# A change to a kernel

A Trainium2 kernel in Tile. Each change is traced through the code before it is run; then its result is given, and at the end why.

## The inputs

From the reference program:

~~~python
D_MODEL = 1024
BATCH = 1
SEQ = 1024
DEPTH = 1
MIX_WIDTH = 2 * D_MODEL
SSD_WIDTH = MIX_WIDTH // 2
SSD_HEAD_DIM = 64
SSD_HEADS = SSD_WIDTH // SSD_HEAD_DIM
SSD_GROUPS = 2
SSD_HEADS_PER_GROUP = SSD_HEADS // SSD_GROUPS
SSD_STATE = 128
SSD_CONV = 4
SSD_CHUNK = 128
SSD_CONV_DIM = SSD_WIDTH + 2 * SSD_GROUPS * SSD_STATE
HGRN_WIDTH = MIX_WIDTH // 4
HGRN_HEAD_DIM = 128
HGRN_HEADS = HGRN_WIDTH // HGRN_HEAD_DIM
HGRN_CHUNK = 64
S5_WIDTH = MIX_WIDTH - SSD_WIDTH - HGRN_WIDTH
S5_GROUP_SIZE = 16
S5_GROUPS = S5_WIDTH // S5_GROUP_SIZE
S5_STATE = 64
S5_MIN_NEG = 1e-4
IN_COLS = SSD_WIDTH + SSD_CONV_DIM + SSD_HEADS + 4 * HGRN_WIDTH + 2 * S5_WIDTH
EPS = 1e-6
kernel_name = "hybrid_ssd_hgrn2_s5_parallel_heads"
_first_inputs = setup_inputs
_narrow_inputs = setup_inputs
~~~

The reference program's inputs, by name, type and shape:

~~~text
x: float32 [1, 1024, 1024]
pre_norm_w: float32 [1, 1024]
post_norm_w: float32 [1, 1024]
w_in: float32 [1, 1024, 5648]
w_out: float32 [1, 2048, 1024]
ssd_conv_w: float32 [1, 4, 1536]
ssd_conv_b: float32 [1, 1536]
ssd_dt_bias: float32 [1, 16]
ssd_a_log: float32 [1, 16]
ssd_d: float32 [1, 16]
ssd_norm_w: float32 [1, 1024]
hgrn_lower_bounds: float32 [1, 512]
hgrn_norm_w: float32 [1, 512]
s5_lambda_re: float32 [1, 32, 64]
s5_lambda_im: float32 [1, 32, 64]
s5_log_step: float32 [1, 32]
s5_b_re: float32 [1, 32, 64, 16]
s5_b_im: float32 [1, 32, 64, 16]
s5_c_re: float32 [1, 32, 16, 64]
s5_c_im: float32 [1, 32, 16, 64]
s5_d: float32 [1, 512]
s5_glu_w: float32 [1, 512, 1024]
s5_glu_b: float32 [1, 1024]
s5_norm_w: float32 [1, 512]
~~~

## The kernel

This version passes the check below. Parts that the changes do not touch are left out, as marked.

~~~python
from contextlib import ExitStack
import concourse.bass as bass
import concourse.tile as tile
from concourse import mybir
from concourse._compat import with_exitstack
F32 = mybir.dt.float32
F32R = mybir.dt.float32r
I32 = mybir.dt.int32
U8 = mybir.dt.uint8
AF = mybir.ActivationFunctionType
ALU = mybir.AluOpType
DRAM = bass.MemoryType.DRAM
PSUM = bass.MemoryType.PSUM
P = 128
D = 1024
L = 1024
KD = D // P
NCH = L // P
EPS = 1e-6
NEG = -3.0e38
Z0, X0, Q0, F0, I0, G0, U0, S0 = 0, 8, 20, 24, 28, 32, 36, 40
HALF = 512
@with_exitstack
def trunk(ctx: ExitStack, tc: tile.TileContext, a: dict, out: bass.AP, dbg=None):
    nc = tc.nc
    V, A, G, T = nc.vector, nc.scalar, nc.gpsimd, nc.tensor
    WQ = nc.scalar
    cst = ctx.enter_context(tc.tile_pool(name="cst", bufs=1))
    sml = ctx.enter_context(tc.tile_pool(name="sml", bufs=2))
    arena = ctx.enter_context(tc.tile_pool(name="arena", bufs=1))
    psum = ctx.enter_context(tc.tile_pool(name="psum", bufs=1, space=PSUM))
    dr = ctx.enter_context(tc.tile_pool(name="dr", bufs=1, space=DRAM))
    pools, home = {}, {}
    def stock(kind, n, cols, dt, pool=arena, tag=None):
        pools.setdefault(kind, [])
        for i in range(n):
            nm = f"{tag or kind}{i}"
            t = pool.tile([P, cols], dt, tag=nm, name=nm)
            home[t.tensor.name] = (kind, t)
            pools[kind].append(t)
# ... lines 41 to 44 left out
    stock("h", NHLF, HALF, F32)
    def get(kind):
        return pools[kind].pop(0)
    def free(*ts_):
        for t in ts_:
            kind, t0 = home[t.tensor.name]
            pools[kind].append(t0)
    phase = ExitStack()
    stock("m", NM, L, F32, phase.enter_context(tc.tile_pool(name="early", bufs=1)))
    banks = {"p": [psum.tile([P, HALF], F32, tag=f"p{i}", name=f"p{i}") for i in range(NPJ)],
             "c": [psum.tile([P, HALF], F32, tag=f"c{i}", name=f"c{i}") for i in range(8 - NPJ)]}
    def ring(kind):
        t = banks[kind].pop(0)
        banks[kind].append(t)
        return t
    def slot():
        return get("m")
    def half():
        return get("h")
    def bank():
        return ring("c")
    def tt(eng, o, x, y, op):
        eng.tensor_tensor(out=o, in0=x, in1=y, op=op)
    def mul(eng, o, x, y):
        eng.tensor_tensor(out=o, in0=x, in1=y, op=ALU.mult)
    def add(eng, o, x, y):
        eng.tensor_tensor(out=o, in0=x, in1=y, op=ALU.add)
    def sub(eng, o, x, y):
        eng.tensor_tensor(out=o, in0=x, in1=y, op=ALU.subtract)
    def ts(eng, o, x, s1, op0, s2=None, op1=None):
        if s2 is None:
            eng.tensor_scalar(out=o, in0=x, scalar1=s1, scalar2=None, op0=op0)
        else:
            eng.tensor_scalar(out=o, in0=x, scalar1=s1, scalar2=s2, op0=op0, op1=op1)
    def stt(o, x, s, y, op0, op1):
        V.scalar_tensor_tensor(out=o, in0=x, scalar=s, in1=y, op0=op0, op1=op1)
    def act(o, x, f, **kw):
        A.activation(out=o, in_=x, func=f, **kw)
    def split(x, hi, lo, eng=None):
        act(hi, x, AF.Copy)
        sub(eng or G, lo, x, hi.bitcast(F32))
    def mm3(o, lh, ll, rh, rl, start, stop):
        T.matmul(o, lh, rh, start=start, stop=False)
        T.matmul(o, lh, rl, start=False, stop=False)
        T.matmul(o, ll, rh, start=False, stop=stop)
    def load_const(name, shape, dt=F32, src=None):
        t = cst.tile(shape, dt, tag=name, name=name)
        nc.sync.dma_start(t, a[name] if src is None else src)
        return t
    def rsqrt(o, v, n, width):
        yt, wt, zt = half(), half(), half()
        y, w, z = yt[:, :n], wt[:, :n], zt[:, :n]
        ts(V, w, v, 1.0 / width, ALU.mult, EPS, ALU.add)
        act(y, w, AF.Abs_reciprocal_sqrt)
        mul(G, z, y, y)
        stt(z, z, -0.5, w, ALU.mult, ALU.mult)
        stt(o, z, 1.5, y, ALU.add, ALU.mult)
        free(yt, wt, zt)
    def c3(x, c=4):
        return x.rearrange("p (c l) -> p c l", c=c)
    def tp3(x):
        return x.rearrange("p (j c) -> p c j", j=8)
    HS = [slice(0, HALF), slice(HALF, L)]
    with tc.high_priority(offset=2 * PRI):
        prew = load_const("pre_w", [P, KD])
    ones = cst.tile([P, P], F32, tag="ones", name="ones")
    V.memset(ones, 1.0)
    warm = cst.tile([P, 1], F32, tag="warm", name="warm")
    A.copy(warm, ones[:, 0:1])
    rsb = cst.tile([P, L], F32, tag="rsb", name="rsb")
    hh, hl, xs = [], [], []
    def begin(ms):
        wr = [get("w") for m in ms]
        for w, m in zip(wr, ms):
            WQ.dma_start(w[:, HS[0]], a["w_in"][m][:, HS[0]])
        for k in range(KD):
            xs.append(slot())
            if k == 0:
                for n in range(2):
                    nc.sync.dma_start(xs[k][:, HS[n]], a["xT"][k][:, HS[n]])
            else:
                nc.sync.dma_start(xs[k], a["xT"][k])
            if k == 3:
# ... lines 128 to 172 left out
    lmask = cst.tile([P, 6, 64], U8, tag="lmask", name="lmask")
    lm = slot()
    nc.sync.dma_start(lm[:, 0:6 * 64], a["lmask"])
    V.tensor_copy(out=lmask.rearrange("p v l -> p (v l)"), in_=lm[:, 0:6 * 64])
    free(lm)
    pmask = load_const("pmask", [P, 2, 64])
    cmask = load_const("cmask", [P, P])
    lbr = load_const("lb", [P, 4])
    def weights(src):
        wr = get("w")
        with tc.high_priority(offset=PRI):
            WQ.dma_start(wr, src)
        out_ = []
        for hf in range(2):
            wh, wl = get("v"), get("v")
            with tc.high_priority(offset=PRI):
                split(wr[:, HS[hf]], wh, wl)
            out_.append((wh, wl))
        free(wr)
        return out_
# ... lines 193 to 205 left out
    def proj_tile(m, kind="m"):
        t = get(kind)
        project(m, lambda ps, n: mul(V, t[:, HS[n]], ps, rsb[:, HS[n]]))
        return t
    def proj_perm(m, kind="x"):
        t = get(kind)
        project(m, lambda ps, n: mul(V, tp3(t)[:, n * 64:(n + 1) * 64, :], ps.rearrange("p (c j) -> p c j", j=8),
                                     rsb[:, HS[n]].rearrange("p (c j) -> p c j", j=8)))
        return t
    def scratch(name, shape):
        return dr.tile(shape, F32, name=name)
# ... lines 217 to 223 left out
    kx_d = [scratch(f"kx{b}", [15 * 16, P]) for b in range(4)]
# ... lines 225 to 227 left out
    ym_d = scratch("ym_d", [NCH, P, D])
    def stage_u(b):
        t = proj_perm(U0 + b)
        nc.sync.dma_start(us_d[b], t.rearrange("p (j c) -> p j c", j=8))
        free(t)
    def stage_g(b):
        t = proj_tile(G0 + b, "x")
        act(t, t, AF.Silu)
        nc.sync.dma_start(gs_d[:, :, b, :].rearrange("c p l -> p c l"), c3(t, NCH))
        free(t)
    def stage_gt(b):
        t = proj_tile(S0 + b, "x")
        act(t, t, AF.Silu)
        nc.sync.dma_start(gt_d[b], t)
        free(t)
    def stage_z(b):
        t = proj_tile(Z0 + b, "x")
        act(t, t, AF.Silu)
        nc.sync.dma_start(zc_d[:, :, b, :].rearrange("c p l -> p c l"), c3(t, NCH))
        free(t)
    cw = load_const("conv_w", [P, 12, 4])
    cb = load_const("conv_b", [P, 12])
    def stage_xbc(i):
        x = proj_tile(X0 + i, "x")
        y = get("x")
        act(y, x, AF.Identity, scale=cw[:, i, 3:4], bias=cb[:, i:i + 1])
        for s in range(1, 4):
            stt(y[:, s:], x[:, :L - s], cw[:, i, 3 - s:4 - s], y[:, s:], ALU.mult, ALU.add)
        act(y, y, AF.Silu)
        nc.sync.dma_start(xc_d[:, :, i, :].rearrange("c p l -> p c l"), c3(y, NCH))
        if dbg is not None:
            nc.sync.dma_start(dbg["xc"][i], y)
        free(x, y)
    lbt = cst.tile([P, 4], F32, tag="lbt", name="lbt")
    lbm = cst.tile([P, 4], F32, tag="lbm", name="lbm")
    sub(V, lbt, lbr, lbr)
    act(lbt, lbt, AF.Exp)
    V.reciprocal(out=lbm, in_=lbt)
    mul(V, lbm, lbt, lbm)
    sub(V, lbt, lbm, lbm)
    ts(V, lbm, lbt, -1.0, ALU.mult, 1.0, ALU.add)
    def value(hd):
        t = proj_tile(I0 + hd)
        v = slot()
        for hf in range(2):
            ps = bank()
            for c in range(4):
                i = hf * 4 + c
                T.transpose(ps[:, c * P:(c + 1) * P], t[:, i * P:(i + 1) * P], ident)
            A.copy(v[:, HS[hf]], ps)
        free(t)
        return c3(v, NCH)
    def hgrn_prep(hd, f, q):
        k = slot()
        act(k, f, AF.Sigmoid, scale=-1.0)
        act(f, f, AF.Sigmoid)
        ts(V, f, f, lbm[:, hd:hd + 1], ALU.mult, lbt[:, hd:hd + 1], ALU.add)
        ts(V, k, k, lbm[:, hd:hd + 1], ALU.mult)
        act(q, q, AF.Silu)
        return f, k, q
    def hgrn_core(hd, f, k, q, v):
        qp, at, tots = slot(), slot(), slot()
        mul(V, qp, q, f)
        def halves(x, h):
            return x.rearrange("p (n t h) -> p n t h", t=2, h=h)
        def product(qq, evac):
            for hf in range(2):
                ps = bank()
                for c in range(4):
                    s = slice((hf * 4 + c) * P, (hf * 4 + c + 1) * P)
                    T.matmul(ps[:, c * P:(c + 1) * P], k[:, s], qq[:, s], start=True, stop=True)
                evac(ps, at[:, HS[hf]])
        def own(t):
            def f(ps, o):
                c2 = [x.rearrange("p (c n t) -> p c n t", c=4, t=2)[:, :, :, t] for x in (o, ps)]
                mul(V, *c2, pmask[:, t:t + 1].to_broadcast([P, 4, 64]))
            return f
        def across(lvl, h):
            def f(ps, o):
                out_ = o.rearrange("p (c n t h) -> p c n t h", c=4, t=2, h=h)[:, :, :, 1, :]
                if h == 2:
                    data = ps.rearrange("p (c n h t) -> p c n h t", c=4, t=2, h=h)[:, :, :, :, 0]
                else:
                    data = ps.rearrange("p (c n t h) -> p c n t h", c=4, t=2, h=h)[:, :, :, 1, :]
                m = lmask[:, lvl].rearrange("p (n h) -> p n h", h=h)
                V.copy_predicated(out=out_, mask=m.unsqueeze(1).to_broadcast([P, 4, 64 // h, h]), data=data)
            return f
        product(q, own(0))
        tot, off, lvl = f, 0, 0
# ... lines 317 to 321 left out
                def both(ps, o):
                    own(1)(ps, o)
                    across(0, 2)(ps, o)
# ... lines 325 to 337 left out
        kt = slot()
# ... lines 339 to 383 left out
    def wout(k, kind, nw, raw="q"):
        wr = get(raw)
        nc.sync.dma_start(wr, a["w_out"][k])
        wh, wl = get(kind), get(kind)
        act(wh, wr, AF.Copy, scale=nw)
        stt(wl, wr, nw, wh.bitcast(F32), ALU.mult, ALU.subtract)
        free(wr)
        return wh, wl
    NG = 8
    sp = {}
    def s5_params():
        tmp_t = slot()
        cols = [tmp_t[:, 32 * i:32 * i + 32] for i in range(32)]
        def c(name):
            if name in ("s5cr", "s5cis", "s5mag8", "s5uc", "s5us"):
                return cst.tile([P, 32], F32, tag=name, name=name)
            return cols.pop(0)
# ... lines 401 to 404 left out
        step, ang, mag = c("s5step"), c("s5ang"), c("s5mag")
# ... lines 406 to 412 left out
        RND = 12582912.0
        ts(V, n, ang, 0.6366197723675814, ALU.mult, RND, ALU.add)
        ts(V, n, n, RND, ALU.subtract)
        stt(r, n, -1.5703125, ang, ALU.mult, ALU.add)
        stt(r, n, -4.8351287841796875e-4, r, ALU.mult, ALU.add)
        stt(r, n, -3.138557740044467e-07, r, ALU.mult, ALU.add)
        mul(V, t0, r, r)
        ts(V, s, t0, 2.718311493989822e-6, ALU.mult, -1.9839334836096632e-4, ALU.add)
        mul(V, s, s, t0)
        stt(s, s, 8.333329385889463e-3, t0, ALU.add, ALU.mult)
        stt(s, s, -1.6666666641626524e-1, t0, ALU.add, ALU.mult)
        stt(s, s, 1.0, r, ALU.add, ALU.mult)
        ts(V, co, t0, 2.439044879627741e-5, ALU.mult, -1.388676377460993e-3, ALU.add)
        mul(V, co, co, t0)
        stt(co, co, 4.16666233237390631894e-2, t0, ALU.add, ALU.mult)
        stt(co, co, -4.99999997251031003120e-1, t0, ALU.add, ALU.mult)
        ts(V, co, co, 1.0, ALU.add)
        ts(V, q, n, 0.25, ALU.mult, RND, ALU.add)
        ts(V, q, q, RND, ALU.subtract)
        stt(q, q, -4.0, n, ALU.mult, ALU.add)
        stt(t0, q, -1.0, q, ALU.mult, ALU.max)
        ts(V, t1, t0, -1.0, ALU.mult, 1.0, ALU.add)
        ts(V, t0, t0, -1.0, ALU.mult, 2.0, ALU.add)
        mul(V, t0, t0, q)
        cosn, sinn = c("s5cos"), c("s5sin")
        mul(V, cosn, t1, co)
        mul(V, n, t0, s)
        sub(V, cosn, cosn, n)
        mul(V, sinn, t0, co)
        mul(V, n, t1, s)
        add(V, sinn, sinn, n)
        pw_re = cst.tile([P, 9, 32], F32, tag="pw_re", name="pw_re")
        pw_im = cst.tile([P, 9, 32], F32, tag="pw_im", name="pw_im")
# ... lines 446 to 453 left out
        V.reciprocal(out=den, in_=den)
        ts(V, t1, pw_re[:, 7], 1.0, ALU.subtract)
        mul(V, cr, t1, lr)
        mul(V, t0, pw_im[:, 7], lim)
# ... lines 458 to 460 left out
        mul(V, t0, t1, lim)
        sub(V, ci, ci, t0)
        mul(V, ci, ci, den)
        cis = c("s5cis")
        ts(V, cis, ci, sg, ALU.mult)
        def cmul(orr, oi, ar, ai, br, bi):
            mul(V, orr, ar, br)
            mul(V, t0, ai, bi)
            sub(V, orr, orr, t0)
            mul(V, oi, ar, bi)
            mul(V, t0, ai, br)
            add(V, oi, oi, t0)
# ... lines 473 to 483 left out
        free(tmp_t)
        sp.update(pr=pw_re, pi=pw_im, cr=cr, cis=cis, mag8=mag8, uc=uc, us=us, sg=sg)
        sp["dm"] = load_const("s5_dm", [P, 16])
        sp["dc"] = load_const("s5_dc", [P, 32])
    def g3(x):
        return x.rearrange("p (g c) -> p g c", g=NG)
    def s5_mats(b):
        gs = slice(b * NG, (b + 1) * NG)
        def gb(x):
            return x[:, gs].unsqueeze(2).to_broadcast([P, NG, 16])
        raw = slot()
        rv = raw[:, 0:512].rearrange("p (i g h) -> p i g h", i=4, g=NG)
        nc.sync.dma_start(rv, a["s5_bc"][:, :, gs, :])
        b1, b2, t0 = [raw[:, i * P:(i + 1) * P].rearrange("p (g h) -> p g h", g=NG) for i in range(4, 7)]
        mul(V, b1, rv[:, 0], gb(sp["cr"]))
        mul(V, t0, rv[:, 1], gb(sp["cis"]))
        sub(V, b1, b1, t0)
        mul(V, b2, rv[:, 1], gb(sp["cr"]))
        mul(V, t0, rv[:, 0], gb(sp["cis"]))
        add(V, b2, b2, t0)
        ts(V, b2, b2, sp["sg"], ALU.mult, -1.0, ALU.mult)
        c1, c2 = rv[:, 2], rv[:, 3]
        ts(V, c1, c1, sp["sg"], ALU.mult)
        ts(V, c2, c2, -1.0, ALU.mult)
        w, v1, ta, tb = slot(), slot(), slot(), slot()
        def g4(x):
            return x.rearrange("p (g i h) -> p g i h", g=NG, i=8)
        def combine(o, x, y, k, op):
            for t, z, pw, eng in ((ta, x, sp["pr"], V), (tb, y, sp["pi"], G)):
                mul(eng, g4(t), z.unsqueeze(2).to_broadcast([P, NG, 8, 16]),
                    pw[:, k:k + 8, gs].rearrange("p i g -> p g i").unsqueeze(3).to_broadcast([P, NG, 8, 16]))
            tt(V, o, ta, tb, op)
        combine(w, b1, b2, 1, ALU.add)
        combine(v1, c1, c2, 0, ALU.add)
        free(ta, tb)
        wg = g3(w)
        kp = bank()
        for g in range(NG):
            T.matmul(kp[:, g * 16:(g + 1) * 16], wg[:, g], c1[:, g], start=True, stop=True)
        kt = sml.tile([P, NG, 16], F32, tag="s5kt", name="s5kt")
        mul(V, kt, sp["dm"].unsqueeze(1).to_broadcast([P, NG, 16]), gb(sp["dc"]))
        add(V, kt, kt, kp[:, 0:P].rearrange("p (g h) -> p g h", g=NG))
        free(raw)
        nc.sync.dma_start(kx_d[b][0:P], kt.rearrange("p g h -> p (g h)"))
        tm = slot()
        kd = kx_d[b]
        nc.sync.dma_start(tm.rearrange("p (r x) -> p r x", r=8),
                          bass.AP(kd.tensor, kd.offset, [[P, P], [16 * P, 8], [1, P]]))
        tq = slot()
        A.copy(tq.rearrange("p (g r h) -> p r g h", r=8, g=NG), tm.rearrange("p (r g h) -> p r g h", r=8, g=NG))
        free(tm)
        e1 = slot()
        for hf in range(2):
            ps = bank()
            for g in range(4):
                T.transpose(ps[:, g * P:(g + 1) * P], wg[:, hf * 4 + g], ident)
            A.copy(e1[:, HS[hf]], ps)
        free(w)
        return tq, v1, e1
    def s5_tables(b):
        ct, st, tmp = slot(), slot(), slot()
        cv, sv = g3(ct), g3(st)
        G.memset(cv[:, :, 0:1], 1.0)
        G.memset(sv[:, :, 0:1], 0.0)
        ph = sml.tile([P, 7, NG], F32, tag="s5ph", name="s5ph")
        pr, pi = ph[:, 5], ph[:, 6]
        for hf in range(2):
            rows = slice(hf * 64, hf * 64 + 64)
            gs = slice((b + hf) * NG, (b + hf + 1) * NG)
            V.tensor_copy(out=pr[rows], in_=sp["uc"][rows, gs])
            V.tensor_copy(out=pi[rows], in_=sp["us"][rows, gs])
        V.tensor_copy(out=cv[:, :, 1:2], in_=pr.unsqueeze(2))
        V.tensor_copy(out=sv[:, :, 1:2], in_=pi.unsqueeze(2))
        n, i = 2, 0
        while n < P:
            nr, ni, sq = ph[:, 2 * i], ph[:, 2 * i + 1], ph[:, 4]
            mul(V, nr, pr, pr)
            mul(V, sq, pi, pi)
            sub(V, nr, nr, sq)
            stt(ni, pr, 2.0, pi, ALU.mult, ALU.mult)
            pr, pi, i = nr, ni, 1 - i
            br = pr.unsqueeze(2).to_broadcast([P, NG, n])
            bi = pi.unsqueeze(2).to_broadcast([P, NG, n])
            tx = tmp[:, 0:NG * n].rearrange("p (g n) -> p g n", g=NG)
            ty = tmp[:, HALF:HALF + NG * n].rearrange("p (g n) -> p g n", g=NG)
            mul(G, tx, sv[:, :, 0:n], bi)
            mul(G, ty, cv[:, :, 0:n], bi)
            mul(V, cv[:, :, n:2 * n], cv[:, :, 0:n], br)
            sub(V, cv[:, :, n:2 * n], cv[:, :, n:2 * n], tx)
            mul(V, sv[:, :, n:2 * n], sv[:, :, 0:n], br)
            add(V, sv[:, :, n:2 * n], sv[:, :, n:2 * n], ty)
            n *= 2
        free(tmp)
        for i, t in enumerate((ct, st)):
            for hf in range(2):
                nc.sync.dma_start(tb_d[b + hf, i], t[hf * 64:hf * 64 + 64])
        free(ct, st)
    def s5_core(b, mats):
        tq, v1, e1 = mats
        RE, IM = slice(0, 64), slice(64, P)
        ct, st = slot(), slot()
        for i, t in enumerate((ct, st)):
            for hf in range(2):
                nc.sync.dma_start(t[hf * 64:hf * 64 + 64], tb_d[b, i])
        gs = slice(b * NG, (b + 1) * NG)
        u = slot()
        uv = g3(u)
        for j in range(8):
            nc.sync.dma_start(
                uv[j * 16:(j + 1) * 16], us_d[b][:, j, :].rearrange("(g h) c -> h g c", h=16))
        r = slot()
        for hf in range(2):
            s = HS[hf]
            p1 = bank()
            for g in range(4):
                i = hf * 4 + g
                T.matmul(p1[:, g * P:(g + 1) * P], g3(e1)[:, i], uv[:, i], start=True, stop=True)
            tx = half()
            mul(V, tx, p1, ct[:, s])
            mul(V, r[RE, s], p1[IM], st[IM, s])
            stt(r[IM, s], p1[RE], -1.0, st[RE, s], ALU.mult, ALU.mult)
            add(G, r[:, s], r[:, s], tx)
            free(tx)
        free(e1)
        rv = g3(r)
        for g in range(NG):
            V.tensor_tensor_scan(out=rv[:, g], data0=sp["mag8"][:, b * NG + g:b * NG + g + 1].to_broadcast([P, P]),
                                 data1=rv[:, g], initial=0.0, op0=ALU.mult, op1=ALU.add)
        pr, pi = slot(), slot()
        for o in (pr, pi):
            G.memset(g3(o)[:, :, 0:1], 0.0)
        before, rest = slice(0, P - 1), slice(1, P)
        mul(G, g3(pi)[IM, :, rest], g3(st)[RE, :, before], rv[RE, :, before])
        mul(V, g3(pr)[:, :, rest], g3(ct)[:, :, before], rv[:, :, before])
        stt(g3(pi)[RE, :, rest], g3(st)[IM, :, before], -1.0, rv[IM, :, before], ALU.mult, ALU.mult)
        add(V, pr, pr, pi)
        free(ct, st, r, pi)
        y = slot()
        for hf in range(2):
            ps = bank()
            for g in range(4):
                i = hf * 4 + g
                o = ps[:, g * P:(g + 1) * P]
                T.matmul(o, g3(tq)[:, i], uv[:, i], start=True, stop=False)
                T.matmul(o, g3(v1)[:, i], g3(pr)[:, i], start=False, stop=True)
            act(y[:, HS[hf]], ps, AF.Gelu_apprx_tanh)
        for j in range(8):
            r0 = (7 - j) * 16
            A.dma_start(
                ys_d[b][:, j, :].rearrange("(g h) c -> h g c", h=16), g3(y)[r0:r0 + 16])
        free(tq, v1, u, pr, y)
    def s5_outputs():
        ys = []
        for b in range(4):
            yh, yl = get("s"), get("s")
            for hf in range(2):
                yt = half()
                nc.sync.dma_start(yt.rearrange("p (j c) -> p j c", j=4), ys_d[b][:, hf * 4:hf * 4 + 4, :])
                split(yt, yh[:, HS[hf]], yl[:, HS[hf]], V)
                free(yt)
            ys.append((yh, yl))
        return ys
    def s5_glu(ys):
        gb = load_const("glu_b", [P, 8])
        tot, rs = [half(), half()], [half(), half()]
        w = []
        for m in range(4):
            wr = get("q")
            nc.sync.dma_start(wr, a["glu_w"][m])
            wh, wl = get("s"), get("s")
            split(wr, wh, wl, V)
            free(wr)
            w.append((c3(wh, 8), c3(wl, 8)))
        for m in range(4):
            o = get("g")
            nc.sync.dma_start(o, gt_d[m])
            ov = o.rearrange("p (c j) -> p j c", j=8)
            wh, wl = w[m]
            for n in range(2):
                pg, pv = bank(), bank()
                for ps, i in ((pg, 1), (pv, 0)):
                    for k in range(4):
                        mm3(ps, wh[:, i * 4 + k], wl[:, i * 4 + k], ys[k][0][:, HS[n]], ys[k][1][:, HS[n]],
                            k == 0, k == 3)
                sg = half()
                act(sg, pg, AF.Sigmoid, bias=gb[:, 4 + m:5 + m])
                stt(sg, pv, gb[:, m:m + 1], sg, ALU.add, ALU.mult)
                on = ov[:, n * 4:n * 4 + 4, :]
                mul(V, on, on, sg.rearrange("p (j c) -> p j c", j=4))
                free(sg)
            for n in range(2):
                if m == 0:
                    act(tot[n], o[:, HS[n]], AF.Square)
                else:
                    sq = half()
                    act(sq, o[:, HS[n]], AF.Square)
                    add(G, tot[n], tot[n], sq)
                    free(sq)
            if dbg is not None:
                nc.sync.dma_start(dbg["s5"][m], o)
            nc.sync.dma_start(sm_d[:, :, m, :].rearrange("c p l -> p c l"), c3(o, NCH))
            free(o)
        for n in range(2):
            ps = bank()
            T.matmul(ps, ones, tot[n], start=True, stop=True)
            rsqrt(rs[n], ps, HALF, 512)
        for x in ys + w:
            free(*x)
        free(*tot)
        return rs
    sd = {}
    def ssd_dt():
        wd = cst.tile([P, KD, 16], F32, tag="wd", name="wd")
        nc.sync.dma_start(wd, a["w_dt"])
        wh = cst.tile([P, KD, 16], F32R, tag="wdh", name="wdh")
        wl = cst.tile([P, KD, 16], F32R, tag="wdl", name="wdl")
        split(wd, wh, wl)
        bias = load_const("dt_bias", [P, 16])
        alog = load_const("a_log", [P, 16])
        aneg = cst.tile([P, 16], F32, tag="aneg", name="aneg")
        act(aneg, alog, AF.Exp)
        ts(V, aneg, aneg, -1.0, ALU.mult)
        raw_t = slot()
        raw = raw_t[:16]
        for n in range(2):
            ps = ring("p")
            s = slice(n * HALF, (n + 1) * HALF)
            for k in range(KD):
                mm3(ps[:16], wh[:, k], wl[:, k], hh[k][:, s], hl[k][:, s], k == 0, k == KD - 1)
            mul(V, raw[:, s], ps[:16], rsb[:16, s])
        pt = bank()
        for c in range(NCH):
            T.transpose(pt[:, c * 16:(c + 1) * 16], raw[:, c * P:(c + 1) * P], ident[:16, :16])
        tmp_t = slot()
        cols = [tmp_t[:, P * i:P * i + P].rearrange("p (c h) -> p c h", h=16) for i in range(8)]
        def c(name):
            if name in ("dtv", "acol"):
                return cst.tile([P, NCH, 16], F32, tag=name, name=name)
            return cols.pop(0)
        x, e, z, z2, s = c("dt"), c("dte"), c("dtz"), c("dtz2"), c("dts")
        add(V, x, pt[:, 0:P].rearrange("p (c h) -> p c h", h=16), bias.unsqueeze(1).to_broadcast([P, NCH, 16]))
        stt(e, x, -1.0, x, ALU.mult, ALU.max)
        act(e, e, AF.Exp, scale=-1.0)
        ts(V, z, e, 2.0, ALU.add)
        V.reciprocal(out=z, in_=z)
        mul(V, z, e, z)
        mul(V, z2, z, z)
        ts(V, s, z2, 1.0 / 17, ALU.mult, 1.0 / 15, ALU.add)
        mul(V, s, s, z2)
        for d in (13, 11, 9, 7, 5, 3):
            stt(s, s, 1.0 / d, z2, ALU.add, ALU.mult)
        stt(s, s, 1.0, z, ALU.add, ALU.mult)
        ts(V, x, x, 0.0, ALU.max)
        dt = c("dtv")
        stt(dt, s, 2.0, x, ALU.mult, ALU.add)
        da = c("dta")
        mul(V, da, dt, aneg.unsqueeze(1).to_broadcast([P, NCH, 16]))
        free(raw_t)
        dat_t, one_t = slot(), slot()
        dat, one = dat_t[:16], one_t[:16]
        G.memset(one, 1.0)
        G.memset(one.rearrange("p (c l) -> p c l", l=P)[:, :, 0:1], 0.0)
        for n in range(2):
            ps = bank()
            for i in range(4):
                T.transpose(ps[:16, i * P:(i + 1) * P], da[:, n * 4 + i], ident)
            A.copy(dat[:, n * HALF:(n + 1) * HALF], ps[:16])
        V.tensor_tensor_scan(out=dat, data0=one, data1=dat, initial=0.0, op0=ALU.mult, op1=ALU.add)
        free(one_t)
        nc.sync.dma_start(ac_d, dat)
        pt = bank()
        for i in range(NCH):
            T.transpose(pt[:, i * 16:(i + 1) * 16], dat[:, i * P:(i + 1) * P], ident[:16, :16])
        ac = c("acol")
        V.tensor_copy(out=ac, in_=pt[:, 0:P].rearrange("p (c h) -> p c h", h=16))
        free(dat_t, tmp_t)
        sd.update(dt=dt, ac=ac)
    def ssd_chunk(c, prev, dsk):
        dt, ac = sd["dt"], sd["ac"]
        xc, bct = slot(), half()
        bc = c3(bct)
        nc.sync.dma_start(xc, xc_d[c, :, 0:8, :].rearrange("p i l -> p (i l)"))
        nc.sync.dma_start(bc, xc_d[c, :, 8:12, :])
        y = slot()
        yv, xv = c3(y, 8), c3(xc, 8)
        last = c == NCH - 1
        new = None if last else slot()
        for g in range(2):
            h0 = g * 8
            rb, seg = slot(), slot()
            rv, sv = c3(rb, 8), c3(seg, 8)
            nc.sync.dma_start(rv, bass.AP(ac_d.tensor, ac_d.offset + h0 * L + c * P, [[0, P], [L, 8], [1, P]]))
            acol = ac[:, c, h0:h0 + 8]
            dtc = dt[:, c, h0:h0 + 8]
            bt, ct = bc[:, g], bc[:, 2 + g]
            gcol = HS[g]
            for h in range(8):
                stt(sv[:, h], rv[:, h], acol[:, h:h + 1], cmask, ALU.subtract, ALU.min)
            act(seg, seg, AF.Exp)
            sps = bank()
            T.matmul(sps[:, 0:P], bt, ct, start=True, stop=True)
            T.transpose(sps[:, P:2 * P], bt, ident)
            mul(V, sv, sv, sps[:, 0:P].unsqueeze(1).to_broadcast([P, 8, P]))
            xp = bank()
            for i in range(4):
                T.transpose(xp[:, i * P:(i + 1) * P], xv[:, g * 4 + i], ident)
            xdt = half()
            xd = c3(xdt, 8)
            mul(V, xd, c3(xp, 8), dtc.unsqueeze(2).to_broadcast([P, 8, 64]))
            if not last:
                btt = sml.tile([P, P], F32, tag="btt", name="btt")
                A.copy(btt, sps[:, P:2 * P])
                de = sml.tile([P, 8], F32, tag="de", name="de")
                sub(V, de.unsqueeze(2), rv[:, :, P - 1:P], acol.unsqueeze(2))
                act(de, de, AF.Exp)
                xet = half()
                mul(G, c3(xet, 8), xd, de.unsqueeze(2).to_broadcast([P, 8, 64]))
                stp = bank()
                T.matmul(stp, btt, xet, start=True, stop=True)
                free(xet)
                if c == 0:
                    A.copy(new[:, gcol], stp)
                else:
                    nv = c3(new[:, gcol], 8)
                    dc = sml.tile([P, 8], F32, tag="dc", name="dc")
                    act(dc.unsqueeze(2), rv[:, :, P - 1:P], AF.Exp)
                    mul(G, nv, c3(prev[:, gcol], 8), dc.unsqueeze(2).to_broadcast([P, 8, 64]))
                    add(V, new[:, gcol], new[:, gcol], stp)
            if c > 0:
                act(rb, rb, AF.Exp)
                mul(G, rv, rv, ct.unsqueeze(1).to_broadcast([P, 8, P]))
            yp = bank()
            for h in range(8):
                o = yp[(h % 2) * 64:(h % 2) * 64 + 64, (h // 2) * P:(h // 2 + 1) * P]
                T.matmul(o, xd[:, h], sv[:, h], start=True, stop=(c == 0))
                if c > 0:
                    T.matmul(o, prev[:, (h0 + h) * 64:(h0 + h + 1) * 64], rv[:, h], start=False, stop=True)
            free(rb, seg, xdt)
            for i in range(4):
                b = g * 4 + i
                stt(yv[:, b], xv[:, b], dsk[:, b:b + 1], yp[:, i * P:(i + 1) * P], ALU.mult, ALU.add)
        free(xc, bct)
        if prev is not None:
            free(prev)
        nc.sync.dma_start(ym_d[c], y)
        free(y)
        return new
    def ssd_gate(c, y):
        nc.sync.dma_start(y, ym_d[c])
        pss = bank()
        sq = half()
        for g in range(2):
            zc = half()
            nc.sync.dma_start(c3(zc), zc_d[c, :, g * 4:g * 4 + 4, :])
            mul(V, y[:, HS[g]], y[:, HS[g]], zc)
            act(zc, y[:, HS[g]], AF.Square)
            add(G, zc[:, 0:2 * P], zc[:, 0:2 * P], zc[:, 2 * P:])
            add(G, sq[:, g * P:(g + 1) * P], zc[:, 0:P], zc[:, P:2 * P])
            free(zc)
        T.matmul(pss[:, 0:2 * P], ones, sq[:, 0:2 * P], start=True, stop=True)
        rst = sq
        rs = c3(rst)
        rsqrt(rst[:, 0:2 * P], pss[:, 0:2 * P], 2 * P, 512)
        yg = y.rearrange("p (g b l) -> p g b l", g=2, b=4)
        mul(V, yg, yg, rs[:, 0:2].unsqueeze(2).to_broadcast([P, 2, 4, P]))
        free(rst)
        if dbg is not None:
            nc.sync.dma_start(dbg["ssd"][c], y)
    def out_prep(c, rs5, kind):
        y, hs = get(kind), get(kind)
        ssd_gate(c, y)
        sm = hs[:, HS[1]]
        nc.sync.dma_start(c3(sm), sm_d[c])
        mul(G, c3(sm), c3(sm), c3(rs5[c // 4])[:, c % 4:c % 4 + 1].to_broadcast([P, 4, P]))
        return y, hs
    def out_gate(c, hs):
        hm, g = hs[:, HS[0]], half()
        nc.sync.dma_start(c3(hm), hm_d[c])
        nc.sync.dma_start(c3(g), gs_d[c])
        mul(G, hm, hm, g)
        free(g)
    def out_final(c, y, hs, w, postw):
        ps = [ring("p"), ring("p")]
        ms = sml.tile([P, 5], F32, tag="ms", name="ms")
        for i, (src, k0) in enumerate(((hs[:, HS[1]], 12), (y[:, HS[0]], 0), (y[:, HS[1]], 4), (hs[:, HS[0]], 8))):
            mh, ml = get("v"), get("v")
            split(src, mh, ml, V)
            for n in range(2):
                for k in range(4):
                    wh, wl = w[k0 + k]
                    mm3(ps[n], c3(mh)[:, k], c3(ml)[:, k], wh[:, HS[n]], wl[:, HS[n]],
                        i == 0 and k == 0, i == 3 and k == 3)
            free(mh, ml)
        free(y, hs)
        xr, o = get("x"), get("x")
        nc.sync.dma_start(xr, a["x"][c * P:(c + 1) * P, :])
        for n in range(2):
            A.copy(o[:, HS[n]], ps[n])
            act(ps[n], ps[n], AF.Square, accum_out=ms[:, 3 + n:4 + n])
        add(V, ms[:, 0:1], ms[:, 3:4], ms[:, 4:5])
        ts(V, ms[:, 0:1], ms[:, 0:1], 1.0 / D, ALU.mult, EPS, ALU.add)
        act(ms[:, 1:2], ms[:, 0:1], AF.Abs_reciprocal_sqrt)
        mul(V, ms[:, 2:3], ms[:, 1:2], ms[:, 1:2])
        stt(ms[:, 2:3], ms[:, 2:3], -0.5, ms[:, 0:1], ALU.mult, ALU.mult)
        stt(ms[:, 3:4], ms[:, 2:3], 1.5, ms[:, 1:2], ALU.add, ALU.mult)
        stt(o, o, ms[:, 3:4], postw, ALU.mult, ALU.mult)
        add(G, o, o, xr)
        nc.sync.dma_start(out[c * P:(c + 1) * P, :], o)
        free(xr, o)
    fill = [(stage_u, i) for i in range(4)] + [(ssd_dt, None)] + [(stage_xbc, i) for i in range(12)]
    fill += [(stage_gt, i) for i in range(4)] + [(stage_z, i) for i in range(8)] + [(stage_g, i) for i in range(4)]
    def filler(n):
        for _ in range(n):
            if fill:
                f, i = fill.pop(0)
                f(*[] if i is None else [i])
    for hd in range(4):
        f, q = first if hd == 0 else (proj_tile(F0 + hd), proj_tile(Q0 + hd))
        v = value(hd)
        hgrn_core(hd, *hgrn_prep(hd, f, q), v)
        if hd == 0:
            s5_params()
            zt = half()
            G.memset(zt[:, 0:P], 0.0)
            for b in range(4):
                nc.sync.dma_start(kx_d[b][P:P + 112], zt[0:112, 0:P])
            free(zt)
        filler(FILL[hd])
    for b in range(4):
        if b % 2 == 0:
            s5_tables(b)
        s5_core(b, s5_mats(b))
        filler(FILL[4 + b])
    filler(len(fill) - 16)
    dsk = load_const("ssd_d", [P, 8])
    mixw = load_const("mix_w", [P, 16])
    prev = None
    for c in range(NCH):
        prev = ssd_chunk(c, prev, dsk)
    filler(4)
    for _ in range(2):
        t = get("x")
        home[t.tensor.name] = ("g", t)
        pools.setdefault("g", []).append(t)
    phase.close()
    late = ctx.enter_context(tc.tile_pool(name="late", bufs=1, reuse_waits="tile"))
    stock("s", 16, L, F32R, late)
    stock("q", NM - 17, L, F32, late)
    postw = late.tile([P, D], F32, tag="postw", name="postw")
    nc.sync.dma_start(postw, a["post_w"].to_broadcast([P, D]))
    rs5 = s5_glu(s5_outputs())
    w = {k: wout(k, "s", mixw[:, k:k + 1]) for k in range(8, 16)}
    filler(8)
    nxt = out_prep(0, rs5, "g")
    filler(4)
    for t in zip(hh, hl):
        free(*t)
    for k in range(8):
        w[k] = wout(k, "r", mixw[:, k:k + 1], "wqw"[k % 3])
    for kind in ("w", "q"):
        for t in pools.pop(kind):
            home[t.tensor.name] = ("x", t)
            pools["x"].append(t)
    pools["g"] = pools["x"]
    out_gate(0, nxt[1])
    for c in range(NCH):
        cur = nxt
        if c < NCH - 1:
            nxt = out_prep(c + 1, rs5, "x")
            out_gate(c + 1, nxt[1])
        out_final(c, *cur, w, postw)
PRI = 3000
FILL = (2, 3, 4, 4, 4, 0, 0, 0)
NM, NX, NW, NR, NV, NHLF, NPJ = 18, 4, 2, 16, 8, 8, 4
def layout(i):
    import numpy as np
    c = np.ascontiguousarray
    f = lambda n: np.asarray(i[n])
    w = f("w_in")[0]
    cols = [(0, 1024), (1024, 2560), (2576, 5648)]
    wk = w.reshape(KD, P, -1)
    w_in = np.concatenate([wk[:, :, lo:hi] for lo, hi in cols], axis=2)
    w_in = w_in.reshape(KD, P, -1, P).transpose(2, 1, 0, 3).reshape(-1, P, KD * P)
    w_dt = wk[:, :, 2560:2576].transpose(1, 0, 2)
    col = lambda v, n: v.reshape(n, P).T
    two = lambda v: np.concatenate([v, v], axis=0)
    bre, bim = f("s5_b_re")[0].transpose(1, 0, 2), f("s5_b_im")[0].transpose(1, 0, 2)
    cre, cim = f("s5_c_re")[0].transpose(2, 0, 1), f("s5_c_im")[0].transpose(2, 0, 1)
    bc = np.stack([np.concatenate([bre, bim]), np.concatenate([bim, bre]),
                   np.concatenate([cre, cim]), np.concatenate([cim, cre])], axis=1)
    glu = f("s5_glu_w")[0].reshape(4, P, 2, 4, P).transpose(3, 1, 2, 0, 4).reshape(4, P, 1024)
    s_, l_ = np.arange(P)[:, None], np.arange(P)[None, :]
    lm = []
    for j in range(1, 7):
        h = 1 << j
        m = (s_ // (2 * h) == l_ // (2 * h)) & (s_ % (2 * h) < h)
        lm.append(m[:, l_[0] % (2 * h) >= h])
    pm = np.stack([s_ == l_[:, 0::2], s_ // 2 == l_[:, 1::2] // 2], axis=1)
    dm = np.zeros((P, 16), np.float32)
    dm[112:, :] = np.eye(16, dtype=np.float32)
    sign = np.concatenate([np.ones((64, 1)), -np.ones((64, 1))]).astype(np.float32)
    d = {
        "x": f("x")[0],
        "xT": f("x")[0].T.reshape(KD, P, L),
        "pre_w": col(f("pre_norm_w")[0], KD),
        "w_in": w_in, "w_dt": w_dt,
        "w_out": f("w_out")[0].reshape(16, P, D),
        "post_w": f("post_norm_w"),
        "conv_w": f("ssd_conv_w")[0].reshape(4, 12, P).transpose(2, 1, 0),
        "conv_b": col(f("ssd_conv_b")[0], 12),
        "dt_bias": np.broadcast_to(f("ssd_dt_bias"), (P, 16)),
        "a_log": np.broadcast_to(f("ssd_a_log"), (P, 16)),
        "ssd_d": col(np.repeat(f("ssd_d")[0], 64), 8),
        "mix_w": col(np.concatenate([f("ssd_norm_w")[0], f("hgrn_norm_w")[0], f("s5_norm_w")[0]]), 16),
        "lb": col(f("hgrn_lower_bounds")[0], 4),
        "lam_re": two(f("s5_lambda_re")[0].T), "lam_im": two(f("s5_lambda_im")[0].T),
        "log_step": np.broadcast_to(f("s5_log_step"), (P, 32)),
        "s5_bc": bc,
        "s5_dc": np.tile(f("s5_d")[0].reshape(32, 16).T, (8, 1)),
        "glu_w": glu, "glu_b": col(f("s5_glu_b")[0], 8),
        "ident": np.eye(P, dtype=np.float32),
        "lmask": np.concatenate(lm, axis=1).astype(np.float32), "pmask": pm.astype(np.float32),
        "cmask": np.where(l_ >= s_, np.float32(0), np.float32(NEG)).astype(np.float32),
        "s5_dm": dm, "ri_sign": sign,
    }
    return {k: c(v) for k, v in d.items()}
def kernel(**inputs):
    import concourse.bacc as bacc
    from concourse.bass_utils import run_bass_kernel_spmd
    arrays = layout(inputs)
    nc = bacc.Bacc("TRN2", target_bir_lowering=False, num_devices=1)
    aps = {k: nc.dram_tensor(f"in_{k}", v.shape, mybir.dt.from_np(v.dtype), kind="ExternalInput").ap()
           for k, v in arrays.items()}
    out = nc.dram_tensor("out_x", (L, D), F32, kind="ExternalOutput").ap()
    with tile.TileContext(nc) as tc:
        trunk(tc, aps, out)
    r = run_bass_kernel_spmd(nc, [{f"in_{k}": v for k, v in arrays.items()}], core_ids=[0])
    return r.results[0]["out_x"].reshape(1, L, D)
~~~

## The check

Each version is built for the chip and then run in the instruction-level simulator with its race detector on. The run must end, and the outputs must be finite and agree with the reference within bounds. A version can fail by a data race, a semaphore race, a deadlock, NaN or inf, wrong values, a read of memory that it has not written, or a refusal by the build. The simulator fills memory that was never written with NaN and refuses most reads of bytes that still belong to an earlier tile. Tile gives a tile its slot at its first write; tiles of one tag take their slots in the order in which the code first writes them, while other ready work may be reordered; a deadlock over slots is found when the kernel is built. The race detector takes semaphore waits and drains, with what follows from them, as order. Queue order serves between TensorE's matmuls and transposes, except in the row-tile case below; on another engine it does not order a compute instruction's write after an earlier compute instruction's read, whatever the distance. It also counts as data races, when nothing orders them, two engines on one PSUM bank and 32-partition quadrant, reads included; two matmuls from different row tiles of one tiling mode into one bank and quadrant; and two Pool instructions in which different Q7 cores both read or both write the same 16 partitions, the cores being counted from each operand's start partition. A wait on an engine's compute instruction covers its earlier compute instructions. Most reads of SBUF or PSUM bytes last written under another tensor's name are refused, padding included.

## Change 1, to the kernel above

~~~diff
--- before.py
+++ after.py
@@ -17,7 +17,6 @@
 KD = D // P
 NCH = L // P
 EPS = 1e-6
-NEG = -3.0e38
 Z0, X0, Q0, F0, I0, G0, U0, S0 = 0, 8, 20, 24, 28, 32, 36, 40
 HALF = 512
 @with_exitstack
@@ -520,11 +519,13 @@
         kp = bank()
         for g in range(NG):
             T.matmul(kp[:, g * 16:(g + 1) * 16], wg[:, g], c1[:, g], start=True, stop=True)
-        kt = sml.tile([P, NG, 16], F32, tag="s5kt", name="s5kt")
+        kth = half()
+        kt = kth[:, 0:P].rearrange("p (g h) -> p g h", g=NG)
         mul(V, kt, sp["dm"].unsqueeze(1).to_broadcast([P, NG, 16]), gb(sp["dc"]))
         add(V, kt, kt, kp[:, 0:P].rearrange("p (g h) -> p g h", g=NG))
         free(raw)
-        nc.sync.dma_start(kx_d[b][0:P], kt.rearrange("p g h -> p (g h)"))
+        nc.sync.dma_start(kx_d[b][0:P], kth[:, 0:P])
+        free(kth)
         tm = slot()
         kd = kx_d[b]
         nc.sync.dma_start(tm.rearrange("p (r x) -> p r x", r=8),
@@ -717,7 +718,7 @@
         tmp_t = slot()
         cols = [tmp_t[:, P * i:P * i + P].rearrange("p (c h) -> p c h", h=16) for i in range(8)]
         def c(name):
-            if name in ("dtv", "acol"):
+            if name in ("dtv", "nac"):
                 return cst.tile([P, NCH, 16], F32, tag=name, name=name)
             return cols.pop(0)
         x, e, z, z2, s = c("dt"), c("dte"), c("dtz"), c("dtz2"), c("dts")
@@ -754,12 +755,12 @@
         pt = bank()
         for i in range(NCH):
             T.transpose(pt[:, i * 16:(i + 1) * 16], dat[:, i * P:(i + 1) * P], ident[:16, :16])
-        ac = c("acol")
-        V.tensor_copy(out=ac, in_=pt[:, 0:P].rearrange("p (c h) -> p c h", h=16))
+        nac = c("nac")
+        ts(V, nac, pt[:, 0:P].rearrange("p (c h) -> p c h", h=16), -1.0, ALU.mult)
         free(dat_t, tmp_t)
-        sd.update(dt=dt, ac=ac)
+        sd.update(dt=dt, nac=nac)
     def ssd_chunk(c, prev, dsk):
-        dt, ac = sd["dt"], sd["ac"]
+        dt, nac = sd["dt"], sd["nac"]
         xc, bct = slot(), half()
         bc = c3(bct)
         nc.sync.dma_start(xc, xc_d[c, :, 0:8, :].rearrange("p i l -> p (i l)"))
@@ -773,17 +774,18 @@
             rb, seg = slot(), slot()
             rv, sv = c3(rb, 8), c3(seg, 8)
             nc.sync.dma_start(rv, bass.AP(ac_d.tensor, ac_d.offset + h0 * L + c * P, [[0, P], [L, 8], [1, P]]))
-            acol = ac[:, c, h0:h0 + 8]
+            nacol = nac[:, c, h0:h0 + 8]
             dtc = dt[:, c, h0:h0 + 8]
             bt, ct = bc[:, g], bc[:, 2 + g]
             gcol = HS[g]
             for h in range(8):
-                stt(sv[:, h], rv[:, h], acol[:, h:h + 1], cmask, ALU.subtract, ALU.min)
-            act(seg, seg, AF.Exp)
+                act(sv[:, h], rv[:, h], AF.Exp, bias=nacol[:, h:h + 1])
             sps = bank()
             T.matmul(sps[:, 0:P], bt, ct, start=True, stop=True)
             T.transpose(sps[:, P:2 * P], bt, ident)
-            mul(V, sv, sv, sps[:, 0:P].unsqueeze(1).to_broadcast([P, 8, P]))
+            sc = sml.tile([P, P], F32, tag="sc", name="sc")
+            mul(V, sc, sps[:, 0:P], cmask)
+            stt(sv, sv, 1.0, sc.unsqueeze(1).to_broadcast([P, 8, P]), ALU.min, ALU.mult)
             xp = bank()
             for i in range(4):
                 T.transpose(xp[:, i * P:(i + 1) * P], xv[:, g * 4 + i], ident)
@@ -794,7 +796,7 @@
                 btt = sml.tile([P, P], F32, tag="btt", name="btt")
                 A.copy(btt, sps[:, P:2 * P])
                 de = sml.tile([P, 8], F32, tag="de", name="de")
-                sub(V, de.unsqueeze(2), rv[:, :, P - 1:P], acol.unsqueeze(2))
+                add(V, de.unsqueeze(2), rv[:, :, P - 1:P], nacol.unsqueeze(2))
                 act(de, de, AF.Exp)
                 xet = half()
                 mul(G, c3(xet, 8), xd, de.unsqueeze(2).to_broadcast([P, 8, 64]))
@@ -810,18 +812,25 @@
                     mul(G, nv, c3(prev[:, gcol], 8), dc.unsqueeze(2).to_broadcast([P, 8, 64]))
                     add(V, new[:, gcol], new[:, gcol], stp)
             if c > 0:
-                act(rb, rb, AF.Exp)
-                mul(G, rv, rv, ct.unsqueeze(1).to_broadcast([P, 8, P]))
+                off, e = bank(), half()
+                for i in range(4):
+                    T.matmul(off[:, i * P:(i + 1) * P], prev[:, (h0 + 2 * i) * 64:(h0 + 2 * i + 2) * 64], ct,
+                             start=True, stop=True)
+                for t in range(2):
+                    rows = slice(t * 64, t * 64 + 64)
+                    act(c3(e)[rows], rb.rearrange("p (i t l) -> p i t l", i=4, t=2)[rows, :, t, :], AF.Exp)
+                mul(V, e, off, e)
             yp = bank()
             for h in range(8):
                 o = yp[(h % 2) * 64:(h % 2) * 64 + 64, (h // 2) * P:(h // 2 + 1) * P]
-                T.matmul(o, xd[:, h], sv[:, h], start=True, stop=(c == 0))
-                if c > 0:
-                    T.matmul(o, prev[:, (h0 + h) * 64:(h0 + h + 1) * 64], rv[:, h], start=False, stop=True)
+                T.matmul(o, xd[:, h], sv[:, h], start=True, stop=True)
             free(rb, seg, xdt)
             for i in range(4):
                 b = g * 4 + i
                 stt(yv[:, b], xv[:, b], dsk[:, b:b + 1], yp[:, i * P:(i + 1) * P], ALU.mult, ALU.add)
+            if c > 0:
+                add(G, y[:, gcol], y[:, gcol], e)
+                free(e)
         free(xc, bct)
         if prev is not None:
             free(prev)
@@ -890,17 +899,11 @@
         add(G, o, o, xr)
         nc.sync.dma_start(out[c * P:(c + 1) * P, :], o)
         free(xr, o)
-    fill = [(stage_u, i) for i in range(4)] + [(ssd_dt, None)] + [(stage_xbc, i) for i in range(12)]
-    fill += [(stage_gt, i) for i in range(4)] + [(stage_z, i) for i in range(8)] + [(stage_g, i) for i in range(4)]
-    def filler(n):
-        for _ in range(n):
-            if fill:
-                f, i = fill.pop(0)
-                f(*[] if i is None else [i])
-    for hd in range(4):
+    dsk = load_const("ssd_d", [P, 8])
+    mixw = load_const("mix_w", [P, 16])
+    def head(hd):
         f, q = first if hd == 0 else (proj_tile(F0 + hd), proj_tile(Q0 + hd))
-        v = value(hd)
-        hgrn_core(hd, *hgrn_prep(hd, f, q), v)
+        hgrn_core(hd, *hgrn_prep(hd, f, q), value(hd))
         if hd == 0:
             s5_params()
             zt = half()
@@ -908,19 +911,20 @@
             for b in range(4):
                 nc.sync.dma_start(kx_d[b][P:P + 112], zt[0:112, 0:P])
             free(zt)
-        filler(FILL[hd])
-    for b in range(4):
+    def batch(b):
         if b % 2 == 0:
             s5_tables(b)
         s5_core(b, s5_mats(b))
-        filler(FILL[4 + b])
-    filler(len(fill) - 16)
-    dsk = load_const("ssd_d", [P, 8])
-    mixw = load_const("mix_w", [P, 16])
-    prev = None
-    for c in range(NCH):
-        prev = ssd_chunk(c, prev, dsk)
-    filler(4)
+    def chunk(c):
+        sd["prev"] = ssd_chunk(c, sd.get("prev"), dsk)
+    steps = {"h": head, "s": batch, "c": chunk, "u": stage_u, "x": stage_xbc, "a": stage_gt, "z": stage_z,
+             "g": stage_g, "d": lambda i: ssd_dt()}
+    done = dict.fromkeys(steps, 0)
+    def emit(plan):
+        for step in plan.replace(" ", ""):
+            steps[step](done[step])
+            done[step] += 1
+    emit(PLAN)
     for _ in range(2):
         t = get("x")
         home[t.tensor.name] = ("g", t)
@@ -933,9 +937,9 @@
     nc.sync.dma_start(postw, a["post_w"].to_broadcast([P, D]))
     rs5 = s5_glu(s5_outputs())
     w = {k: wout(k, "s", mixw[:, k:k + 1]) for k in range(8, 16)}
-    filler(8)
+    emit("z" * (8 - done["z"]))
     nxt = out_prep(0, rs5, "g")
-    filler(4)
+    emit("g" * (4 - done["g"]))
     for t in zip(hh, hl):
         free(*t)
     for k in range(8):
@@ -953,7 +957,7 @@
             out_gate(c + 1, nxt[1])
         out_final(c, *cur, w, postw)
 PRI = 3000
-FILL = (2, 3, 4, 4, 4, 0, 0, 0)
+PLAN = "huu huud hxxxx hxxxx sxxxx sss cccccccc aaaa"
 NM, NX, NW, NR, NV, NHLF, NPJ = 18, 4, 2, 16, 8, 8, 4
 def layout(i):
     import numpy as np
@@ -1003,7 +1007,7 @@
         "glu_w": glu, "glu_b": col(f("s5_glu_b")[0], 8),
         "ident": np.eye(P, dtype=np.float32),
         "lmask": np.concatenate(lm, axis=1).astype(np.float32), "pmask": pm.astype(np.float32),
-        "cmask": np.where(l_ >= s_, np.float32(0), np.float32(NEG)).astype(np.float32),
+        "cmask": (l_ >= s_).astype(np.float32),
         "s5_dm": dm, "ri_sign": sign,
     }
     return {k: c(v) for k, v in d.items()}
~~~

### Trace

1. Hunks in order.
- `NEG` is removed from the module constants.
- `s5_mats`: `kt` moves from sml tag `s5kt` to columns 0..127 of a `half()`.
- `ssd_dt`: cst tile `acol` becomes `nac`, the negated cumulative sum, written by `ts` from PSUM.
- `ssd_chunk`, scores: eight `stt` plus one `act` become eight `act(... AF.Exp, bias=nacol[:, h:h+1])`. New sml tag `sc`; `sv` is clamped with min 1 and multiplied.
- `ssd_chunk`, `de`: `sub` becomes `add` with `nacol`.
- `ssd_chunk`, carried state: scaling `rv` on Pool and accumulating in `yp` becomes a bank `off`, a half `e`, and a Pool add into `y`.
- Driver: `filler`/`FILL` become `emit`/`PLAN`; `dsk` and `mixw` load earlier; `value` is evaluated after `hgrn_prep`.
- `cmask` becomes 0/1.

2. `NEG`: its printed use was in `layout`'s `cmask`, which the last hunk rewrites. The new value is `(l_ >= s_).astype(np.float32)`, shape [128,128], matching `load_const("cmask", [P, P])`. The partly omitted regions cannot be searched for the name.

3. `kth`: NHLF is 8 and `s5_mats` holds no other half here. `mul(V, kt, ...)` writes all 128 columns, `add` reads kt and one PSUM bank, and the DMA sends `kth[:, 0:P]`, exactly the written bytes. The view (g h) = 8·16 = 128 keeps the old order. The half returns to its pool after the DMA is written; the next writer meets the same tile object, so the write-after-read is a tracked dependency. Clean.

4. `nac`: `ts(V, nac, pt..., -1.0, ALU.mult)` has one PSUM input and an SBUF output, legal for VectorE. `c("nac")` goes to cst; `cols` now supplies dt, dte, dtz, dtz2, dts and dta, six of eight. `sd` carries `nac`, and both later readers use that name. The bias is a [128,1] fp32 operand, which the Trainium skill on ScalarE allows as a per-partition pointer.

5. Sign and mask. The act gives exp(ac[l] − ac[s]) on row s, column l. The scan resets per chunk, because `one` is 0 at each chunk's column 0. Since `aneg` is negative and dt nonnegative, ac falls along l. For l ≥ s the exponent is at most 0, the value at most 1, and min 1 does not alter it. `sc` is the score times 0/1, so the product is the old one.

6. Does l < s break it? The exponent there is a positive sum of up to 127 steps. With rates near 16 and dt near 0.1 it can pass 88, and exp returns inf in `seg`. Could inf·0 make NaN? The order is `stt(sv, sv, 1.0, sc..., ALU.min, ALU.mult)`: min(inf, 1) = 1 first, then 1·0 = 0. The matmul therefore sees finite values. Whether such a transient inf arises depends on input values not printed, and it cannot reach an output. A check that objected to an intermediate inf would be the remaining exposure.

7. Shapes: `sv` is [128,8,128], `sc.unsqueeze(1).to_broadcast([P, 8, P])` matches, and both are SBUF from partition 0. `sc` costs 512 B per buffer, as the removed `s5kt` did. Every trip writes `sc` in full before the stt reads it, and two buffers rotate with no holder beyond that stt.

8. Carried state, c = 1, g = 0. i = 0 takes `prev[:, 0:128]`, heads 0 and 1, as stationary and `ct` [128 states,128 l] as moving. Output row t·64+d is head t, dim d; columns i·128.. . That is where `yp` puts head h: rows (h%2)·64, columns (h//2)·128. For g = 1, i = 3: (8+6)·64 = 896 to 1024, the end of `prev`. The factor e at rows t·64.. takes `rb` viewed (i t l), head 2i+t; both sides are [64,4,128] on the same partitions. Hence e = exp(ac[l])·(C·state). The old code scaled `ct` before the contraction; algebraically equal. `rb` is no longer exponentiated in place, so `dc` and `e` both read raw sums, as they must.

9. `mul(V, e, off, e)` has a single PSUM input. Both act calls together write all 128 rows and 512 columns of `e` first. `add(G, y[:, gcol], ..., e)` touches only SBUF; HS[g] is blocks g·4 to g·4+3, which the preceding stt calls wrote. Pool sees the same 16 partitions per core on all operands. `ym_d` is stored after both groups. At c = 0 neither `e` nor the add exists.

10. Banks: ring "c" has 4. A middle chunk takes sps, xp, stp, off, yp, five, so yp lands on the sps bank. Is sps still needed? Its readers `mul(V, sc, ...)` and `A.copy(btt, ...)` are both written earlier, so yp's matmuls have tracked waits on them. Next g: sps takes xp's bank, already read by the xd mul. In the last chunk there are four. Every matmul in yp has start and stop set, so no partial sum sits open when another start clears bits. K is 128, so there are no row tiles; the halves at rows 0 and 64 are column tiles, on different quadrants.

11. Halves live at once: bct, xdt, then xet (freed) or e: three of 8. Slots in `head`: f, q, k, then t and v, five of 18, below the eight inside the core (its body is partly omitted).

12. `PLAN`: u 2+2, d, x 4+4+4, h 4, s 4, c 8, a 4. The old sequence was FILL 2, 3, 4, 4, 4 = 17 of 33; `filler(len(fill) - 16)` was zero, then chunks, then four `stage_gt`. The order is identical, so d precedes the chunks and x finishes before c. `done["z"]` is 0, giving eight, then four g. `sd.get("prev")` is None at c = 0, later the returned slot. `first` is bound in omitted lines, as before.

13. Forecast: no fault follows from the printed lines. The riskiest new access is the unclamped exponential above the diagonal; ALU.min before ALU.mult in the `stt` closes it. The fifth bank on a four-bank ring closes because sps is fully read first. What residual doubt remains lies with an intermediate inf. A pass is expected.

Verdict before the run: it passes the check (chance of passing: 85 in 100).

### Result

The version produced NaN or inf.

~~~text
NonfiniteError: dt.float32@m16_126_set:[[1024, 128], [1, 128]]_acted has 7750 nonfinite elements, 47.30224609375%
~~~

## Trying a fix

Step 6 names this exposure: the `act` into `sv[:, h]` overflows for l < s. The 7750 nonfinite elements are 47.30 percent of its 128 by 128 output, fewer than the 8128 below the diagonal. Its `ALU.min` comes after `AF.Exp`; the exponent must be bounded before it.

~~~diff
--- before.py
+++ after.py
@@ -780,5 +780,6 @@
             gcol = HS[g]
             for h in range(8):
-                act(sv[:, h], rv[:, h], AF.Exp, bias=nacol[:, h:h + 1])
+                ts(V, sv[:, h], rv[:, h], nacol[:, h:h + 1], ALU.add, 0.0, ALU.min)
+            act(seg, seg, AF.Exp)
             sps = bank()
             T.matmul(sps[:, 0:P], bt, ct, start=True, stop=True)
@@ -786,5 +787,5 @@
             sc = sml.tile([P, P], F32, tag="sc", name="sc")
             mul(V, sc, sps[:, 0:P], cmask)
-            stt(sv, sv, 1.0, sc.unsqueeze(1).to_broadcast([P, 8, P]), ALU.min, ALU.mult)
+            mul(V, sv, sv, sc.unsqueeze(1).to_broadcast([P, 8, P]))
             xp = bank()
             for i in range(4):
~~~

The exponent is now at most 0 before `AF.Exp`, so `seg` lies between 0 and 1. Entries with l >= s keep their value, and the others become 1 and are multiplied by the zeros in `sc`. No tile, bank or half is added. The other exponentials, in `de`, `dc` and `e`, have nonpositive arguments. What remains is a fault later in the chunk that the early stop hid, such as one in `off`, and the printed code shows none. Chance of passing: 86 in 100.

The patched version passed the check.

The pass confirms that bounding the exponent before `AF.Exp` clears the check; the patched version was not run on a chip. The first hunk cures the fault. The second only drops a clamp that is then redundant, and neither hunk was tested alone. Given up is the sum folded into the `act` bias: eight VectorE `ts` return before one Exp, as the eight `stt` stood. The `sc`, `off` and `PLAN` parts stay.

## Why change 1 failed

The message names `_acted`, so the simulator stopped at the result of an activation and not at an output. In the passing kernel, `ALU.min` with `cmask` (0 or `NEG`) ran before `act(seg, seg, AF.Exp)`, so every exponent that reached the Exp was at most 0.

On a chip the order of change 1 likely yields right values, since min(inf, 1) = 1 before the multiplication. This is arithmetic from the code and not run. On that reading the patch removes the inf that the check rejects and leaves the outputs as they would have been.

The trace in hindsight. Step 6 stopped short. It found the overflow and asked about it, then answered only whether NaN reaches the matmul: "it cannot reach an output". The check lists "NaN or inf" as a failure, and that list does not limit it to the outputs. The step named "A check that objected to an intermediate inf" as remaining exposure, yet the forecast treated it as residual doubt. Step 13 was also wrong to say that `ALU.min` before `ALU.mult` "closes it": the `act` has already written the inf. Its "above the diagonal" is wrong as well: in `sv` the row is s and the column is l, so the entries with l < s lie below the diagonal.

The run overflowed sooner than the example in step 6, where 1.6 per step needs some 55 steps. The 8634 finite elements are the 8256 on or above the diagonal and 378 more, which equal 127 + 126 + 125; that fits overflow from the fourth step.

What the printed code did show is that the removed `stt(..., ALU.subtract, ALU.min)` bounded the exponent for any input, while the new `act` has no bound. Step 5 had already set out that the sum falls along l, which makes every masked exponent nonnegative. The bank recount in step 10 and the plan order in step 12 hold, and the patched version passed with both unchanged.

To carry over. When a change moves a mask or clamp from before an Exp to after it, bound the exponent over the masked entries too; under a check that rejects inf on the way, a later `ALU.min` does not excuse the overflow.
